# A change to a kernel

A Trainium2 kernel in raw Bass. Each change is traced through the code before it is run; then its result is given, and at the end why.

## The inputs

From the reference program:

~~~python
D_MODEL = 1024
BATCH = 1
SEQ = 128
DEPTH = 2
DEC_BATCH = 1
DEC_SEQ = 128
PAST_LEN = 128
GRID_W = 64
N_HEADS = 16
HEAD_DIM = D_MODEL // N_HEADS
D_DECAY_LORA = 64
D_AAA_LORA = 64
D_GATE_LORA = 128
GN_EPS = 64e-5
RMS_EPS = 1e-6
WIN_H = 8
WIN_W = 16
Q_COLS = 16
K_SPAN = Q_COLS + WIN_W
D_FF = 2816
N_EXPERTS = 8
TOP_K = 2
D_FF_EXPERT = 2816
ATTN_SCALE = HEAD_DIM ** -0.5
kernel_name = 'hybrid_rwkv7_natten_flow_step'
~~~

The reference program's inputs, by name, type and shape:

~~~text
x_prompt: float32 [1, 128, 1024]
x_sample: float32 [1, 128, 1024]
state_l0: float32 [1, 2, 16, 64, 64]
cache_k_l1: float32 [1, 16, 128, 64]
cache_v_l1: float32 [1, 16, 128, 64]
c: float32 [1, 1024]
c_ctx: float32 [1024]
l0_mod_w: float32 [1024, 6144]
l0_mod_b: float32 [6144]
l0_norm_mix_pre: float32 [1024]
l0_norm_mix_post: float32 [1024]
l0_norm_ffn_pre: float32 [1024]
l0_norm_ffn_post: float32 [1024]
l0_mu: float32 [6, 1024]
l0_wr: float32 [1024, 1024]
l0_wk: float32 [1024, 1024]
l0_wv: float32 [1024, 1024]
l0_wo: float32 [1024, 1024]
l0_w0: float32 [2, 1024]
l0_w1: float32 [2, 1024, 64]
l0_w2: float32 [2, 64, 1024]
l0_a0: float32 [2, 1024]
l0_a1: float32 [2, 1024, 64]
l0_a2: float32 [2, 64, 1024]
l0_g1: float32 [1024, 128]
l0_g2: float32 [128, 1024]
l0_k_k: float32 [1024]
l0_k_a: float32 [1024]
l0_r_k: float32 [16, 64]
l0_lnx_w: float32 [1024]
l0_lnx_b: float32 [1024]
l0_ffn_wg: float32 [1024, 2816]
l0_ffn_wu: float32 [1024, 2816]
l0_ffn_wd: float32 [2816, 1024]
l1_mod_w: float32 [1024, 6144]
l1_mod_b: float32 [6144]
l1_norm_mix_pre: float32 [1024]
l1_norm_mix_post: float32 [1024]
l1_norm_ffn_pre: float32 [1024]
l1_norm_ffn_post: float32 [1024]
l1_wqkv: float32 [1024, 3072]
l1_wo: float32 [1024, 1024]
l1_rpb: float32 [16, 15, 31]
l1_router_w: float32 [1024, 8]
l1_router_b: float32 [8]
l1_exp_wg: float32 [8, 1024, 2816]
l1_exp_wu: float32 [8, 1024, 2816]
l1_exp_wd: float32 [8, 2816, 1024]
~~~

## The kernel

This version passes the check below. Parts that the changes do not touch are left out, as marked.

~~~python
from contextlib import ExitStack
import concourse.bass as bass
import numpy as np
from concourse import mybir
F32 = mybir.dt.float32
F32R = mybir.dt.float32r
I32 = mybir.dt.int32
ALU = mybir.AluOpType
ACT = mybir.ActivationFunctionType
AX = mybir.AxisListType.X
P = 128
D = 1024
H = 16
N = D // H
# ... lines 15 to 46 left out
EARLY = 4
# ... lines 48 to 100 left out
        self.eng, self.sem, self.before, self.n, self.lead = eng, sem, 0, 0, 0
# ... lines 102 to 106 left out
        self.before, self.n, self.per = self.before + self.n, 0, per
# ... lines 108 to 117 left out
def build(nc, a):
    with ExitStack() as ctx:
# ... lines 120 to 162 left out
        def mod_block(l, m):
            first = 2 * (MIDDLE if l else EARLY)
# ... lines 165 to 167 left out
            s = slot("late", m - 2 * EARLY) if m >= 2 * EARLY else slot(f"mod{l}", m)
# ... lines 169 to 328 left out
        for name, n in (("mod0", 2 * EARLY), ("mod1", 2 * EARLY), ("ffn", FFN_LOADS), ("late", 2 * (MIDDLE - EARLY)),
# ... lines 330 to 337 left out
        def mod_arrived(eng, l, m):
            late = m - 2 * (MIDDLE if l else EARLY)
            if m < 2 * EARLY:
                arrived(eng, f"mod{l}", m)
            elif late < 0:
                arrived(eng, "late", m - 2 * EARLY)
            else:
                turns = sum((x - late) % LATE == 0 for x in range(MOD_LOADS - 2 * EARLY)) if l else 0
                eng.wait_ge(late_full[late % LATE], 16 * (late // LATE + 1 + turns))
        def mod_bank(l, t):
            if t < EARLY:
# ... lines 349 to 366 left out
        def _(sp):
# ... lines 368 to 383 left out
            for m in range(2 * EARLY):
                load("mod0", m, a["w_mod"][0, m])
            sp.dma_start(LORA, a["w_lora"]).then_inc(lora_full, 16)
            for m in range(2 * EARLY, MOD_LOADS):
                late = m - 2 * EARLY
# ... lines 389 to 408 left out
            for m in range(2 * EARLY):
# ... lines 410 to 417 left out
            for late in range(2 * (MIDDLE - EARLY)):
                sp.wait_ge(lo_ready, UNITS["ffn"] + 2 * (FFN_LOADS - 6 + late))
                load("late", late, a["w_mod"][1, 2 * EARLY + late])
# ... lines 421 to 501 left out
        def _(pe):
# ... lines 503 to 509 left out
            def turn(l, t):
                pe.wait_ge(row_sbuf, MOD_TILES * l + t + 1)
                for f in range(4):
                    j = 4 * t + f
                    if t < EARLY:
                        out = PS[4 * l][:, 2 * j:2 * j + 2]
                    else:
                        j -= 4 * EARLY
                        at = 2 * j + (128 if l == 0 else 0)
                        out = PS[7 if l else 0][:, at:at + 2]
                    last = mm(out, ROW[l][t % 2][:, P * f:P * f + P], con("join"), start=True, stop=True)
                last.then_inc(mod_psum, 1)
            def accumulate(l, t):
                if MOD_TILES * l + t >= 2:
                    pe.wait_ge(row_sbuf, MOD_TILES * l + t - 1)
                out = PS[mod_bank(l, t)]
                for half in range(2):
                    m = 2 * t + half
                    mod_arrived(pe, l, m)
                    w = mod_block(l, m)
                    for k in range(4):
                        last = mm(out[MW * k:MW * k + MW, :], COND[:, 4 * half + k], w[:, 512 * k:512 * k + 512],
                                  start=(half == 0), stop=(half == 1))
                    last.then_inc(mod_used, 1)
            def modulation(l, lo, hi):
                for t in range(lo, hi):
                    accumulate(l, t)
                    if t > lo:
                        turn(l, t - 1)
                turn(l, hi - 1)
# ... lines 540 to 590 left out
            def prep_lora(c, p):
                _, w2 = wblock(p)
                pe.wait_ge(prep_act, 4 * c + 1)
                for n in range(2):
                    for e in range(2):
                        rows = slice(N * e, N * e + N)
                        last = mm(PS[4 + e][:, TT * n:TT * n + TT], w2[rows, n], HID[rows, n],
                                  start=True, stop=True)
                last.then_inc(prep_psum, 1)
            def prep_norm(c):
                pe.wait_ge(prep_pool, 3 * c + 1)
                if not (isinstance(c, int) and c == 0):
                    pe.wait_ge(prep_dve, 6 * (c - 1) + 6)
                mm(PS[6][:, 0:TT], HEADS, SQ, start=True, stop=True).then_inc(prep_psum, 1)
# ... lines 605 to 621 left out
            def gram(e, c, p, k):
# ... lines 623 to 625 left out
                for q in (0, 2, 1, 3):
                    if use and q in (0, 2):
                        pe.wait_ge(gram_sbuf, 2 * use - 1 + q // 2)
                    rows, cs = heads(q)
                    out = PS[2 + q // 2][:, 256 * (q % 2):256 * (q % 2) + 256].rearrange("p (k t) -> p k t", k=2)
                    last = mm(out, (BT if k == 1 else KT)[p][rows, e, cs], AR[p][e][rows, :, cs], start=True, stop=True)
# ... lines 632 to 650 left out
            def right_side(c, p):
# ... lines 652 to 654 left out
                for e in range(2):
                    for q in range(4):
                        rows, _ = heads(q)
                        at = 2 * N * e + N * (q % 2)
                        mm(PS[q // 2][:, at:at + N], GK[p][e][:, q, 0], VN[p][:, q % 2, rows],
                           start=True, stop=(q % 2 == 0))
                    for q in (1, 3):
                        rows, cs = heads(q)
                        at = 2 * N * e + N
                        last = mm(PS[q // 2][:, at:at + N], AR[p][e][rows, 0, cs], S0P[p][rows, e], start=False, stop=True)
# ... lines 665 to 675 left out
                for q in range(4):
                    last = mm(PS[e][then, N * q:N * q + N], GB[p][e][first, q, 0, then], U[e][first, q],
                              start=True, stop=True)
                last.then_inc(chain_psum[e], 1)
            def solve2(e, c, p):
                then = HALVES[1 - e]
                pe.wait_ge(chain_sbuf[e], CH * c + 2)
                for q in range(4):
                    last = mm(PS[e][then, 256 + N * q:256 + N * q + N], TR[p][e][then, q], WU[e][then, q],
                              start=True, stop=True)
                last.then_inc(chain_psum[e], 1)
            def outputs(c, p):
                for e in range(2):
                    pe.wait_ge(chain_sbuf[e], CH * c + 3)
                pe.wait_ge(prep_dve, 6 * c + 6)
                if not (isinstance(c, int) and c == 0):
                    pe.wait_ge(gn_root, c)
                for g in range(G):
                    both = [(q, *heads(q)) for q in (g, 2 + g)]
                    for e in range(2):
                        for q, rows, cs in both:
                            mm(PS[7][rows, cs], VN[p][:, g, rows], GK[p][e][:, q, 1], start=(e == 0), stop=False)
                    if g:
                        for e in range(2):
                            for q, rows, cs in both:
                                mm(PS[7][rows, cs], S0P[p][rows, e], AR[p][e][rows, 1, cs], start=False, stop=False)
                    for e in range(2):
                        for q, rows, cs in both:
                            mm(PS[7][rows, cs], U[e][:, q], GB[p][e][:, q, 1], start=False, stop=(e == 1))
                for e in range(2):
                    both = [(hl, slice(N * hl, N * hl + N)) for hl in range(2)]
                    cols = slice(TT + N * e, TT + N * e + N)
                    for hl, rows in both:
                        mm(PS[7][rows, cols], U[e][:, 2 * hl], HATN[p][:, 2 * e, rows], start=True, stop=False)
                    for hl, rows in both:
                        last = mm(PS[7][rows, cols], VN[p][:, 0, rows], HATN[p][:, 2 * e + 1, rows],
                                  start=False, stop=True)
                last.then_inc(gn_psum, 1)
            def gn_mean(c):
                pe.wait_ge(gn_sbuf, 2 * c + 1)
                mm(PS[7][:, 0:TT], HEADS, YT, start=True, stop=True).then_inc(gn_psum, 1)
            def gn_var(c):
                pe.wait_ge(gn_sbuf, 2 * c + 2)
                mm(PS[7][:, 0:TT], HEADS, YQ, start=True, stop=True).then_inc(gn_psum, 1)
            def mix_step(c, p, prep, ahead, tail):
                if prep is not None:
                    prep_lora(*prep)
                if tail:
                    gn_mean(c - 1)
                for n in range(1, 6):
                    for e in range(2):
                        level_z(e, c, p, n)
                    if prep is not None and n == 1:
                        prep_norm(prep[0])
                    if ahead is not None and n > 1:
                        prep_project(*ahead, (n - 2) // 2, n % 2)
                    if tail and n == 2:
                        gn_var(c - 1)
                    for e in range(2):
                        level_d(e, c, p, n)
                    if ahead is not None and n > 3:
                        prep_project(*ahead, 2, n - 4)
                if ahead is not None:
                    prep_gate(ahead[2])
                right_side(c, p)
                if prep is not None:
                    prep_coef(prep[0])
                for n, f in enumerate((solve0, solve1, solve2)):
                    if prep is not None:
                        gram(n % 2, prep[0], prep[1], 1 + n // 2)
                    for e in range(2):
                        f(e, c, p)
                    if prep is not None and n == 0:
                        prep_hat(prep[0])
                if prep is not None:
                    gram(1, prep[0], prep[1], 2)
                outputs(c, p)
            pe.wait_ge(cond_ready, 2)
            pe.wait_ge(con_in, 16)
            norm_sum(1)
# ... lines 756 to 762 stand in the diff
                pe.wait_ge(mixed_ready, n + 1)
# ... lines 764 to 775 stand in the diff
            modulation(0, 8, MOD_TILES)
            prep_coef(0)
            prep_hat(0)
            pe.wait_ge(mod_ready, 2)
            for k in range(1, 3):
                for e in range(2):
                    gram(e, 0, 0, k)
            mix_step(0, 0, (1, 1), (2, 1, 0), False)
            for i in range(2):
                mix_step(2 * i + 1, 1, (2 * i + 2, 0), (2 * i + 3, i + 1, 1), True)
                mix_step(2 * i + 2, 0, (2 * i + 3, 1), (2 * i + 4, i + 2, 0), True)
            mix_step(5, 1, (6, 0), (7, 3, 1), True)
            mix_step(6, 0, (7, 1), None, True)
            mix_step(7, 1, None, None, True)
            gn_mean(7)
            gn_var(7)
            pe.wait_ge(z_ready, C)
            project_out(0, HT)
            modulation(1, 0, EARLY)
            norm_sum(3)
            def gate_up(phase, base, j, s, n, groups):
                def by(parts):
                    def run(w):
                        for g in range(groups):
                            for k in range(2):
                                for i, x in enumerate(parts):
                                    last = mm(PS[2 * (s % 2) + g], x[:, 2 * n + k, T * g:T * g + T],
                                              w[:, 512 * k:512 * k + 512],
                                              start=(n == 0 and k == 0 and i == 0 and len(parts) == 2),
                                              stop=(n == 3 and k == 1 and len(parts) == 1))
                        return last
                    return run
                if phase == "ffn" and s == 0:
                    pe.wait_ge(xhi_quarter, n + 1)
                    pe.wait_ge(xlo_quarter, n + 1)
                unit(phase, gu_unit(s, n), j, by((XHI, XLO)), by((XHI,)))
            def turn_hidden(base, s, groups):
                pe.wait_ge(hm_ready, base + s + 1)
                for g in range(groups):
                    for f in range(2):
                        at = T * (groups * f + g)
                        last = nc.tensor.transpose(PS[2 * (s % 2)][:, at:at + T], HM[:, g, P * f:P * f + P], IDENT)
                last.then_inc(ht_psum, 1)
            def down(phase, base, j, s, f, groups):
                if f == 0:
                    pe.wait_ge(hhi_ready, base + s + 1)
                    pe.wait_ge(hlo_ready, base + s + 1)
                def by(parts):
                    def run(w):
                        for g in range(groups):
                            for half in range(2):
                                for i, h in enumerate(parts):
                                    last = mm(PS[4 + 2 * g + half], h[:, s % 2, f, T * g:T * g + T],
                                              w[:, 512 * half:512 * half + 512],
                                              start=(s == 0 and f == 0 and i == 0 and len(parts) == 2),
                                              stop=(s == NS - 1 and f == 1 and len(parts) == 1))
                        return last
                    return run
                unit(phase, down_unit(s, f), j, by((HHI, HLO)), by((HHI,)))
            def turn_tokens(j):
                pe.wait_ge(xn_full, 16 * j + 16)
                for c in range(C):
                    last = nc.tensor.transpose(PS[6 + c // 4][:, P * (c % 4):P * (c % 4) + P], XN[:, P * c:P * c + P],
                                               IDENT)
                last.then_inc(xt_psum, 1)
            def swiglu(phase, base, h, groups, j=0):
                if phase == "exp":
                    pe.wait_ge(xhi_ready, h + 1)
                    pe.wait_ge(x_split, h + 1)
                for s in range(NS):
                    for n in range(4):
                        gate_up(phase, base, h, s, n, groups)
                        if n == 1 and s:
                            turn_hidden(base, s - 1, groups)
                    if phase == "exp" and s == 1:
                        pe.wait_ge(down_free, j + 1)
                    for f in range(2):
                        if s:
                            down(phase, base, h, s - 1, f, groups)
                        if s == NS - 1 and f == 0:
# ... lines 856 to 915 left out
            accumulate(1, 4)
            turn_outputs(0)
            accumulate(1, 5)
            turn(1, 4)
            norm_sum(5, B[0])
            turn(1, 5)
# ... lines 922 to 938 left out
            def scores(c, p):
# ... lines 940 to 944 left out
                for hl in range(2):
                    rows = slice(N * hl, N * hl + N)
                    for g in range(G):
                        mm(PS[2 + hl][:, P * g:P * g + P], QK[p][rows, 0, T * g:T * g + T],
                           QK[p][rows, 1, T * g:T * g + T], start=True, stop=True)
                    last = mm(PS[2 + hl][:, 2 * P:3 * P], QK[p][rows, 0, T:2 * T], ctx_k[rows],
                              start=True, stop=True)
                last.then_inc(score_psum, 1)
            def attend(c, p, r):
# ... lines 954 to 968 left out
                for hl in range(2):
                    rows = slice(N * hl, N * hl + N)
                    mm(PS[6][rows, 0:T], VA[p][:, 0, rows], PT[:, hl, 0:P], start=True, stop=True)
                    mm(PS[6][rows, T:2 * T], VA[p][:, 1, rows], PT[:, hl, P:2 * P], start=True, stop=False)
                    last = mm(PS[6][rows, T:2 * T], ctx_v[:, rows], PT[:, hl, 2 * P:3 * P], start=False, stop=True)
# ... lines 974 to 983 left out
            modulation(1, MIDDLE, 10)
# ... lines 985 to 992 left out
                if c % 4 == 3:
                    last.then_inc(hn_psum, 1)
            rw = col("router_w").rearrange("p (c e) -> p c e", c=C)
            for g in range(G):
                for c in range(C):
                    last = mm(PS[4][:, NE * g:NE * g + NE], HT[:, c, T * g:T * g + T], rw[:, c],
                              start=(c == 0), stop=(c == C - 1))
            last.then_inc(logit_psum, 1)
            pe.wait_ge(chosen, 1)
            ch = RT["CH"]
            mm(PS[5][:, 0:NE], SEEN[:, 0, 0], ch[:, 0], start=True, stop=True)
            mm(PS[5][:, NE:2 * NE], ONES, ch[:, 0], start=True, stop=False)
            mm(PS[5][:, NE:2 * NE], SEEN[:, 0, 0], ch[:, 1], start=False, stop=True)
            mm(PS[5][:, 2 * NE:3 * NE], ONES, ch[:, 0], start=True, stop=False)
            mm(PS[5][:, 2 * NE:3 * NE], ONES, ch[:, 1], start=False, stop=True).then_inc(place_psum, 1)
            pe.wait_ge(down_free, 1)
            modulation(1, 10, MOD_TILES)
            pe.wait_ge(mod_ready, 6)
            pe.wait_ge(jobs_ready, 1)
            heavies = pe.value_load(JOBI[0:1, NJ:NJ + 1], min_val=NHEAVY, max_val=NHEAVY + NOVER)
            turn_tokens(0)
            def heavy(h, j):
                swiglu("exp", NS * h + NS, h, 1, j)
            heavy(0, 0)
            with pe.Fori(0, 2) as i:
                light(i, 2 * i + 1)
                heavy(i + 1, 2 * i + 2)
            light(2, 5)
            light(3, 6)
            with pe.Fori(NHEAVY - 1, heavies) as h:
                heavy(h, h + NLIGHT)
            turn_outputs(1)
        @block.scalar
        def _(act):
            order = Order(act, act_order)
            fn = nc.scalar.activation
            act.dma_start(COL, a["cols"]).then_inc(col_in, 16)
            act.dma_start(XT, a["x"]).then_inc(x_in, 16)
            act.dma_start(CON, a["cons"]).then_inc(con_in, 16)
            act.wait_ge(col_in, 16)
            act.wait_ge(cond_ready, 1)
            fn(COND[:, :, 0:G], col("cond").rearrange("p (c g) -> p c g", g=G), ACT.Silu).then_inc(cond_ready, 1)
            def split(phase, u, h=0, j=0):
                at = 2 * FFN_LOADS * h + UNITS[phase] + u
                if u % 2 == 0:
                    arrived(act, phase, u // 2, j)
                if not isinstance(at, int) or at >= NBUF:
                    act.wait_ge(hi_used, at - NBUF + 1)
                    act.wait_ge(lo_ready, at - NBUF + 1)
                fn(HI[:, u % NBUF], raw_unit(phase, u), ACT.Copy).then_inc(hi_ready, 1)
            def rows(l, lo, hi):
                for t in range(lo, hi):
                    act.wait_ge(mod_used, MOD_LOADS * l + 2 * t + 2)
                    if MOD_TILES * l + t >= 2:
                        act.wait_ge(mod_psum, MOD_TILES * l + t - 1)
                    fn(ROW[l][t % 2], PS[mod_bank(l, t)], ACT.Copy).then_inc(row_sbuf, 1)
            def square(b, src, dst=B[1]):
                fn(dst[:, 2 * b:2 * b + 2], src, ACT.Square).then_inc(sq_ready, 1)
            def norm_root(n):
                act.wait_ge(sum_ready, seq(n))
                if n > 1:
                    free, at = {2: (h_ready, 1), 3: (x_ready, 4), 5: (h_quarter, 4), 6: (h_quarter, 8),
                                7: (x_ready, 12)}[n]
                    act.wait_ge(free, at)
                fn(RMS, PS[1][:, 0:TT], ACT.Sqrt, scale=1.0 / D, bias=BIASES[:, 0:1]).then_inc(root_ready, 1)
            def norm(n, src):
                for b in range(4):
                    if src is XT and n > 1:
                        act.wait_ge(x_ready, 4 * (n // 2 - 1) + b + 1)
                    square(b, src[:, 2 * b:2 * b + 2])
                norm_root(n)
            def wo_out(l):
                for b in range(4):
                    act.wait_ge(wo_psum[l], b + 1)
                    bank = PS[2 + b % 2].rearrange("p (c t) -> p c t", c=2)
                    square(b, bank, B[1 + l])
                    fn(B[0][:, 2 * b:2 * b + 2], bank, ACT.Copy).then_inc(wo_sbuf[l], 1)
                norm_root(2 + 4 * l)
            act.wait_ge(x_in, 16)
            for b in range(4):
# ... lines 1073 to 1086 stand in the diff
                if not first:
                    act.wait_ge(prep_pool, 3 * c)
                fn(RKV[:, 0:2], PS[4].rearrange("p (n t) -> p n t", n=2), ACT.Copy)
                act.wait_ge(rkv_psum, 2 * c + 2)
                if not first:
                    act.wait_ge(prep_dve, 6 * c)
                fn(RKV[:, 2], PS[5][:, 0:TT], ACT.Copy)
                gate = GATE[:, c] if isinstance(c, int) else GATE[:, bass.ds(c, 1)].rearrange("p a t -> p (a t)")
                fn(gate, PS[5][:, TT:2 * TT], ACT.Copy).then_inc(prep_act, 1)
            def prep_tanh(c, p):
                act.wait_ge(prep_psum, 4 * c + 1)
                act.wait_ge(prep_dve, 6 * c + 1)
                for e in range(2):
                    fn(THW[:, e], PS[4 + e][:, 0:TT], ACT.Tanh, scale=0.5, bias=PP[p][:, e:e + 1])
                for e in range(2):
                    last = fn(THA[:, e], PS[4 + e][:, TT:2 * TT], ACT.Tanh, scale=0.5,
                              bias=PP[p][:, 2 + e:3 + e])
                order(last)
                order(fn(LD, THW, ACT.Identity, scale=-0.5 * DECAY, bias=BIASES[:, 2:3]))
                order(fn(THW, THA, ACT.Identity, scale=PP[p][:, 5:6], bias=PP[p][:, 6:7]))
                fn(THA, THA, ACT.Identity, scale=-0.5, bias=BIASES[:, 3:4]).then_inc(prep_act, 1)
            def prep_root(c):
                act.wait_ge(prep_dve, 6 * c + 2)
                fn(ROOT, SQ, ACT.Sqrt).then_inc(prep_act, 1)
            def prep_exp(c):
                act.wait_ge(prep_dve, 6 * c + 3)
                fn(PW, CUM, ACT.Exp)
                act.wait_ge(prep_pool, 3 * c + 2)
                fn(PINV, CUM, ACT.Exp, scale=-1.0)
                fn(PX, CUX, ACT.Exp).then_inc(prep_act, 1)
            def right_side(c):
                act.wait_ge(rhs_psum, c + 1)
                for hl in range(2):
                    last = fn(RHSA[:, :, 2 * hl:2 * hl + 2], PS[hl][:, 0:4 * N].rearrange("p (e g i) -> p e g i", e=2, g=2),
                              ACT.Copy)
                last.then_inc(rhs_sbuf, 1)
            def solve0(e, c):
                act.wait_ge(chain_psum[e], CH * c + 1)
                fn(U[e], PS[e][:, 4 * N:8 * N].rearrange("p (q i) -> p q i", q=4), ACT.Copy).then_inc(chain_sbuf[e], 1)
            def solve1(e, c):
                then = HALVES[1 - e]
                act.wait_ge(chain_psum[e], CH * c + 2)
                fn(WU[e][then], PS[e][then, 0:4 * N].rearrange("p (q i) -> p q i", q=4), ACT.Copy)\
                    .then_inc(chain_sbuf[e], 1)
            def outputs(c):
                act.wait_ge(gn_psum, 3 * c + 1)
                if not (isinstance(c, int) and c == 0):
                    act.wait_ge(state_out, 16 * c)
                fn(SFIN, PS[7][:, TT:TT + 2 * N], ACT.Copy).then_inc(state_ready, 1)
                fn(YT, PS[7][:, 0:TT], ACT.Copy).then_inc(gn_sbuf, 1)
                act.wait_ge(state_ready, c + 1)
                dst = a["out_state"][c] if isinstance(c, int) else \
                    a["out_state"][bass.ds(c, 1)].rearrange("a p n -> (a p) n")
                act.dma_start(dst, SFIN).then_inc(state_out, 16)
            def gn_root_(c):
                act.wait_ge(gn_psum, 3 * c + 3)
                if not (isinstance(c, int) and c == 0):
                    act.wait_ge(z_ready, c)
                fn(YR, PS[7][:, 0:TT], ACT.Sqrt, scale=1.0 / N, bias=BIASES[:, 1:2]).then_inc(gn_root, 1)
            def mix_step(c, prep, ahead, tail):
                if prep is not None:
                    prep_tanh(*prep)
                if tail:
                    gn_root_(c - 1)
                if prep is not None:
                    prep_root(prep[0])
                    prep_exp(prep[0])
                right_side(c)
                for f in (solve0, solve1):
                    for e in range(2):
                        f(e, c)
                if ahead is not None:
                    prep_rkv(ahead)
# ... lines 1160 to 1167 stand in the diff
            mix_step(0, (1, 1), 2, False)
            with act.Fori(0, 2) as i:
                order.enter(i, STEPS_ACT_MIX)
                mix_step(2 * i + 1, (2 * i + 2, 0), 2 * i + 3, True)
                mix_step(2 * i + 2, (2 * i + 3, 1), 2 * i + 4, True)
                order.leave(2)
            mix_step(5, (6, 0), 7, True)
            mix_step(6, (7, 1), None, True)
            mix_step(7, None, None, True)
            gn_root_(7)
            wo_out(0)
            rows(1, 0, EARLY)
            norm(3, XT)
            def swiglu(phase, base, h, groups, j=0, l=0):
                width = T * groups
                def gate(s):
                    act.wait_ge(lo_used, 2 * FFN_LOADS * h + UNITS[phase] + gu_unit(s, 3) + 1)
                    if not (phase == "ffn" and s == 0):
                        act.wait_ge(hm_ready, base + s)
                    if phase == "exp" and s == 0:
                        act.wait_ge(y_free, stored(h, l))
                    for g in range(groups):
                        last = fn(SG[:, g], PS[2 * (s % 2) + g][:, 0:FB], ACT.Silu)
                    last.then_inc(sg_ready, 1)
                def hidden(s):
                    act.wait_ge(ht_psum, base + s + 1)
                    fn(HHI[:, s % 2, :, 0:width], PS[2 * (s % 2)][:, 0:2 * width].rearrange("p (f t) -> p f t", f=2),
                       ACT.Copy).then_inc(hhi_ready, 1)
                for s in range(NS):
                    for n in range(4):
                        if gu_unit(s, n) >= (NBUF if phase == "ffn" else AHEAD):
                            split(phase, gu_unit(s, n), h, j)
                        if n == 0 and s:
                            gate(s - 1)
                    if s:
                        hidden(s - 1)
                        for f in range(2):
                            split(phase, down_unit(s - 1, f), h, j)
                gate(NS - 1)
                split(phase, down_unit(NS - 1, 0), h, j)
                hidden(NS - 1)
                split(phase, down_unit(NS - 1, 1), h, j)
            for u in range(NBUF):
                split("ffn", u)
            for b in range(4):
                act.wait_ge(h_quarter, b + 1)
                fn(XHI[:, 2 * b:2 * b + 2], HT[:, 2 * b:2 * b + 2], ACT.Copy).then_inc(xhi_quarter, 1)
            swiglu("ffn", 0, 0, G)
            act.wait_ge(lo_used, UNITS["exp"])
            for g in range(G):
                for half in range(2):
                    last = fn(flat[0][:, 512 * (2 * g + half):512 * (2 * g + half) + 512], PS[4 + 2 * g + half], ACT.Square, accum_out=NSUM[:, g, half:half + 1])
            last.then_inc(nsum_act, 1)
            act.wait_ge(nsum_dve, 1)
            fn(NROOT, NSUM[:, :, 0], ACT.Sqrt, scale=1.0 / D, bias=BIASES[:, 0:1]).then_inc(nsum_act, 1)
            act.wait_ge(nsum_dve, 2)
            for half in range(2):
                fn(YNAT[:, 0, 512 * half:512 * half + 512], PS[4 + half], ACT.Copy, scale=NROOT[:, 0:1])\
                    .then_inc(yn_act, 1)
            rows(1, 4, 5)
            for b in range(4):
                act.wait_ge(x_ready, 4 + b + 1)
                square(b, XT[:, 2 * b:2 * b + 2], B[0])
            rows(1, 5, 6)
            norm_root(5)
            def attend_in(c, p):
                act.wait_ge(qkv_psum, 2 * c + 1)
                if not isinstance(c, int) or c >= 2:
                    half = (c - p) * 8
                    act.wait_ge(kv_out[p], 2 * half)
                    act.wait_ge(att_psum, c - 1)
                fn(QK[p], PS[0].rearrange("p (n t) -> p n t", n=2), ACT.Copy).then_inc(qkv_sbuf, 1)
                act.wait_ge(qkv_psum, 2 * c + 2)
                fn(VA[p], PS[1][:, 0:TT].rearrange("p (g i) -> p g i", g=G), ACT.Copy).then_inc(qkv_sbuf, 1)
            def attend(c, nxt):
                act.wait_ge(score_ready, 2 * c + 2)
                if not (isinstance(c, int) and c == 0):
                    act.wait_ge(prob_ready, c)
                for hl in range(2):
                    for s, (lo, hi) in enumerate(((0, P), (P, 3 * P))):
# ... lines 1248 to 1268 left out
            rows(1, MIDDLE, 8)
            for b in range(4):
                act.wait_ge(x_ready, 8 + b + 1)
                square(b, XT[:, 2 * b:2 * b + 2])
                if b < 2:
                    rows(1, 8 + b, 9 + b)
# ... lines 1275 to 1281 left out
            rows(1, 10, MOD_TILES)
# ... lines 1283 to 1483 left out
        def _(dve):
# ... lines 1485 to 1554 left out
            gains(1, 0, PS[0], 0, EARLY)
# ... lines 1556 to 1698 left out
            gains(2, 0, PS[0][:, 128:512], EARLY, MOD_TILES)
# ... lines 1700 to 1720 left out
            gains(3, 1, PS[4], 0, EARLY)
# ... lines 1722 to 1773 left out
            gains(4, 1, PS[7], EARLY, MIDDLE)
# ... lines 1775 to 1802 left out
            gains(5, 1, PS[7][:, 8 * (MIDDLE - EARLY):], MIDDLE, 10)
# ... lines 1804 to 1873 left out
            gains(6, 1, PS[7][:, 8 * (10 - EARLY):], 10, MOD_TILES)
# ... lines 1875 to 1995 left out
~~~

## The check

Each version is built for the chip and then run in the instruction-level simulator with its race detector on. The run must end, and the outputs must be finite and agree with the reference within bounds. A version can fail by a data race, a semaphore race, a deadlock, NaN or inf, wrong values, a read of memory that it has not written, or a refusal by the build. The simulator fills memory that was never written with NaN and refuses most reads of bytes that still belong to an earlier tile.

## Change 1, to the kernel above

~~~diff
--- before.py
+++ after.py
@@ -756,7 +756,7 @@
             modulation(0, 0, EARLY)
             pe.wait_ge(root_ready, 1)
             pe.wait_ge(mod_ready, 1)
-            modulation(0, EARLY, EARLY + 2)
+            accumulate(0, EARLY)
             pe.wait_ge(lora_full, 16)
             w1 = LORA.rearrange("p (n k m) -> p n k m", n=3, k=C)
             for n in range(3):
@@ -764,12 +764,16 @@
                 for kc in range(C):
                     last = mm(PS[2 + n][:, 0:TT], w1[:, n, kc], B[n][:, kc], start=(kc == 0), stop=(kc == C - 1))
                 last.then_inc(hid_psum, 1)
-            accumulate(0, 6)
+                if n == 0:
+                    turn(0, EARLY)
+            accumulate(0, EARLY + 1)
             pe.wait_ge(hid_sbuf, 3)
             prep_rkv(0, 0, 0)
             prep_lora(0, 0)
+            turn(0, 5)
+            accumulate(0, 6)
+            prep_norm(0)
             accumulate(0, 7)
-            prep_norm(0)
             turn(0, 6)
             prep_rkv(1, 0, 1)
             turn(0, 7)
@@ -1073,14 +1077,14 @@
                 square(b, XT[:, 2 * b:2 * b + 2])
             act.wait_ge(eps_ready, 1)
             norm_root(1)
-            rows(0, 0, EARLY + 2)
+            rows(0, 0, EARLY + 1)
             act.wait_ge(hid_psum, 1)
             fn(HID[:, 0], PS[2][:, 0:TT], ACT.Tanh).then_inc(hid_sbuf, 1)
             act.wait_ge(hid_psum, 2)
             fn(HID[:, 1], PS[3][:, 0:TT], ACT.Copy).then_inc(hid_sbuf, 1)
             act.wait_ge(hid_psum, 3)
             fn(HID[:, 2], PS[4][:, 0:TT], ACT.Sigmoid).then_inc(hid_sbuf, 1)
-            rows(0, 6, 7)
+            rows(0, 5, 6)
             def prep_rkv(c):
                 first = isinstance(c, int) and c == 0
                 act.wait_ge(rkv_psum, 2 * c + 1)
@@ -1160,8 +1164,9 @@
                 outputs(c)
             prep_rkv(0)
             prep_tanh(0, 0)
+            rows(0, 6, 7)
+            prep_root(0)
             rows(0, 7, 8)
-            prep_root(0)
             prep_exp(0)
             rows(0, 8, MOD_TILES)
             prep_rkv(1)
~~~

### Trace

1. The hunks in order.
 - PE: `modulation(0, EARLY, EARLY + 2)` becomes `accumulate(0, EARLY)`. It touches the bank `mod_bank(0,4)` and `mod_used`; turns 4 and 5 leave this place.
 - PE, LoRA loop: `turn(0, EARLY)` after n=0. It touches `ROW[0][0]`, PS[0] and `mod_psum`.
 - PE: `accumulate(0, 6)` becomes `accumulate(0, EARLY + 1)`, that is t=5.
 - PE, after `prep_lora(0, 0)`: `turn(0, 5)`, `accumulate(0, 6)`, then `prep_norm(0)`, now ahead of `accumulate(0, 7)`. PS[6] and `prep_psum` are involved.
 - ACT: rows 0..4 come first, row 5 after the three HID writes, row 6 after `prep_tanh`, and row 7 after `prep_root`. `row_sbuf` is involved.

2. Are all tiles still done once and in order? PE accumulates 0..3, 4, 5, 6, 7, then 8 and up. Turns run 0..3, 4, 5, 6, 7, 8 and up. ACT rows run 0–4, 5, 6, 7, 8 and up. Each counter therefore still names the tile its formula assumes: `mod_used` is 2t+2, and `mod_psum` and `row_sbuf` are t+1.

3. ROW reuse. `rows` waits `mod_psum >= t - 1`. Row 4 needs 3 (turn 2 has read `ROW[0][0]`), row 5 needs 4, row 6 needs 5 (turn 4), row 7 needs 6 (turn 5). Each value belongs to the same-parity predecessor. Turns read after `row_sbuf >= t + 1`: 5, 6, 7, 8. Closed by these two waits.

4. Does the interleaving stall at the LoRA loop? PE issues accumulate 4 on `row_sbuf >= 3`, and ACT gets there through rows 0..2. LoRA n=0 gives `hid_psum` 1. Turn 4 waits `row_sbuf` 5; ACT reaches row 4 with `mod_used` 10 and `mod_psum` 3, needing no LoRA result. LoRA n=1,2 follow, then accumulate 5 on `row_sbuf >= 4`. ACT then writes HID on `hid_psum` 1, 2, 3, and row 5 on `mod_used` 12. No cycle.

5. The next stretch. PE waits `hid_sbuf` 3, runs `prep_rkv(0,0,0)`, then `prep_lora`, which needs `prep_act` 1. ACT gives that at the end of `prep_rkv(0)`, after row 5, whose inputs are already issued. `prep_tanh` needs `prep_psum` 1 from `prep_lora`. Turn 5 needs `row_sbuf` 6, already passed by ACT. Accumulate 6 needs 5. Row 6 needs `mod_used` 14 and `mod_psum` 5, both available.

6. Could `prep_norm` and `prep_root` wait on each other? `prep_norm` waits `prep_pool` 1; in the old order it also preceded `prep_root`. `prep_root` waits `prep_dve` 2, and PE now issues the norm without needing row 7. Row 7 needs `mod_used` 16 from accumulate 7, which waits `row_sbuf` 6, and `mod_psum` 6 from turn 5. Turn 6 needs row 6, done before `prep_root`; turn 7 needs row 8 of the count, supplied before `prep_exp`. Closed, so far as Pool's left-out waits allow.

7. PSUM banks of the tiles. Does accumulate 5, now beside the HID reads of PS[2], PS[3] and PS[4], collide? `mod_bank` for t >= EARLY is left out. The old code put accumulate 6 directly after LoRA, accumulate 7 after `prep_lora` into PS[4] and PS[5], and accumulate 8 before any printed wait for the PS[6] reader. If the bank alternates by parity, even tiles avoid PS[2..4] and odd ones avoid PS[4..6]; PS[3] for odd ones is not excluded by the print. The wait `row_sbuf >= t - 1` fits alternation of two banks: tile t-2 is evacuated before tile t is written. PS[1] and PS[7] have no printed use in this window after `root_ready`.

8. PS[0]. Turn 4 writes columns 128..135 and turn 5 columns 136..143. Gains 1 reads PS[0], and `mod_ready` 1 is waited before. These are single start/stop matmuls; the Trainium skill's PSUM page says a first matmul clears bits across the bank, not data, and no multi-matmul group is open in PS[0]. The LoRA group in PS[2] has stopped before turn 4.

9. PS[6]: `prep_norm` with `start=True` now precedes accumulate 7. Overwriting would need `mod_bank(0,7)` to be PS[6]; the old order, accumulate 7 then `prep_norm` with no row 7 wait, would then have lost tile 7. Closed by that old pair.

10. Loads. Before `prep_rkv(0,0,0)` the old `mod_used` was 14, now 12. Would SP hold the first projection weights behind a late load waiting for 13 or 14? Those lines are left out; nothing printed shows such an order.

11. Weighing: semaphore counts, ROW reuse and printed cycles close. The riskiest new access is accumulate 5 beside the HID reads, supported by the bank inference in step 7 and by `row_sbuf >= t - 1` for its own bank. The remaining doubts are that bank and the hidden SP order. The forecast is a pass.

Verdict before the run: it passes the check (chance of passing: 77 in 100).

### Result

The version passed the check. It also gave the right result on a Trainium2 chip.

## Why change 1 passed

A near version deadlocked:

~~~text
DeadlockException: Deadlock detected!
simulate(): machine quiescent with 44 timeline(s) still parked — deadlock:
  core 0 I-12028: parked on SemWait { wait: SyncWait { sync_type: semaphore, id: 165, ant_name: Some("prep_act"), wait_mode: sem_ge_imm, wait_value: Some(1), wait_reg: None }, receive_overhead_ns: 8 }
  core 0 I-12613: parked on SemWait { wait: SyncWait { sync_type: semaphore, id: 164, ant_name: Some("prep_psum"), wait_mode: sem_ge_imm, wait_value: Some(2), wait_reg: None }, receive_overhead_ns: 7 }
[cut]
~~~

From that version to this one:

~~~diff
--- before.py
+++ after.py
@@ -1085,5 +1085,5 @@
             act.wait_ge(hid_psum, 3)
             fn(HID[:, 2], PS[4][:, 0:TT], ACT.Sigmoid).then_inc(hid_sbuf, 1)
-            rows(0, 5, 7)
+            rows(0, 5, 6)
             def prep_rkv(c):
                 first = isinstance(c, int) and c == 0
@@ -1165,6 +1165,7 @@
             prep_rkv(0)
             prep_tanh(0, 0)
+            rows(0, 6, 7)
+            prep_root(0)
             rows(0, 7, 8)
-            prep_root(0)
             prep_exp(0)
             rows(0, 8, MOD_TILES)
~~~

The most fragile place is where ACT evacuates tile 6. `accumulate(0, 6)` now sits on PE behind `prep_lora(0, 0)`, whose first wait is `pe.wait_ge(prep_act, 4 * c + 1)`, that is 1. ACT raises `prep_act` to 1 only at the end of `prep_rkv(0)`. Row 6 waits `mod_used` 2*6+2 = 14, which only `accumulate(0, 6)` can bring.

This version keeps `rows(0, 5, 6)` ahead of `prep_rkv(0)`. Row 5 needs `mod_used` 12, given by `accumulate(0, EARLY + 1)` before `prep_lora`, and `mod_psum` 4, given by turn 3. Row 6 comes after `prep_tanh(0, 0)`, by which time `prep_act` 1 has been raised.

The near version had `rows(0, 5, 7)` there. ACT would stop at row 6 before `prep_rkv(0)`, while PE stopped before `accumulate(0, 6)`. The message shows `prep_act` parked at 1, which matches `prep_lora`. The wait for `prep_psum` 2 is likely a reader of `prep_norm`, which PE issues after `prep_lora`. ACT's own parked wait is in the cut part, so its place at row 6 is likely, read from the code.

The rule, from the code: on in-order queues, a wait must not precede the increment that its own producer needs.

The trace in hindsight. Step 5 decided it: `prep_act` 1 comes "after row 5, whose inputs are already issued", and row 6 follows `prep_tanh`. Step 4 supplies the row 5 count, `mod_used` 12. 

Step 7 rested on the left-out `mod_bank` and an alternation guess, step 10 on left-out SP lines, step 6 on Pool's left-out waits. The pass shows no collision reported and no hang in these runs; the correct chip run agrees. It does not prove the guessed banks. Step 11 named the bank access as riskiest, while the near version's fault was at row 6, which step 5 had closed.

To carry over. When tile work is moved past a handshake between two in-order engines, check that the consumer's matching step moves past it too: ask for each wait ahead of an increment whether its producer sits behind a wait for that same increment.
